# A change to a kernel

A Trainium2 kernel in raw Bass. Each change is traced through the code before it is run; then its result is given, and at the end why.

## The inputs

From the reference program:

~~~python
D_MODEL = 1024
BATCH = 1
SEQ = 256
DEPTH = 1
ATT_Q_HEADS = 8
ATT_KV_HEADS = 2
ATT_HEAD_DIM = 64
WINDOW = 128
ATT_BLOCK = 128
GLA_HEADS = 4
GLA_DK = 64
GLA_DV = 128
GLA_GATE_RANK = 16
GLA_GATE_NORMALIZER = 16.0
GLA_CHUNK = 64
N_EXPERTS = 32
TOP_K = 4
D_EXPERT = 1024
SWIGLU_LIMIT = 7.0
SWIGLU_ALPHA = 1.702
MOE_BLOCK = 128
NORM_EPS = 1e-6
ATT_WIDTH = ATT_Q_HEADS * ATT_HEAD_DIM
ATT_KV_WIDTH = ATT_KV_HEADS * ATT_HEAD_DIM
GLA_K_WIDTH = GLA_HEADS * GLA_DK
GLA_V_WIDTH = GLA_HEADS * GLA_DV
MIX_WIDTH = ATT_WIDTH + GLA_V_WIDTH
IN_SPLITS = (ATT_WIDTH, ATT_KV_WIDTH, ATT_KV_WIDTH, GLA_K_WIDTH, GLA_K_WIDTH, GLA_V_WIDTH, GLA_V_WIDTH, GLA_GATE_RANK)
IN_WIDTH = 2 * ATT_WIDTH + 2 * ATT_KV_WIDTH + 2 * GLA_K_WIDTH + 2 * GLA_V_WIDTH + GLA_GATE_RANK - ATT_WIDTH
HEAD_DIM = 64
NSA_HEADS = 4
NSA_W = NSA_HEADS * HEAD_DIM
NSA_CMP_LEN = 32
NSA_CMP_STRIDE = 16
NSA_CMP_HIDDEN = 256
NSA_SEL_BLOCK = 64
NSA_TOPN = 16
NSA_WINDOW = 512
MOBA_HEADS = 4
BIG = 1e9
def setup_inputs(seed=0):
    out = dict(first_inputs(seed))
    for name, value in second_inputs(seed + 1).items():
        if name != "x":
            out[name + "_2"] = value
    for name, value in third_inputs(seed + 2).items():
        if name != "x":
            out[name + "_3"] = value
    return out
def setup_inputs(seed=0):
    import zlib
    import numpy as np
    out = dict(_drawn_inputs(seed))
    spreads = {}
    factors = {'g_post_mix': 2.821,
     'g_post_ffn': 5.619,
     'sinks': 3.042,
     'b_mlp1': 4.62,
     'b_mlp2': 5.574,
     'c_3': 8.0,
     'w_ada_3': 8.0,
     'b_ada_3': 8.0,
     'norm1_3': 8.0,
     'norm2_3': 8.0,
     'w_in_3': 8.0,
     'w_ret_o_3': 8.0,
     'q_norm_3': 8.0,
     'kv_norm_3': 8.0,
     'w_uq_3': 8.0,
     'w_ukv_3': 8.0,
     'w_mla_o_3': 8.0,
     'w_out_3': 8.0,
     'w_grp_3': 8.0,
     'b_grp_3': 64.0,
     'w_exp_3': 8.0,
     'b_exp_3': 64.0,
     'w1_3': 8.0,
     'w3_3': 8.0,
     'w2_3': 8.0,
     'final_norm_3': 7.933}
    for name, (base, spread) in spreads.items():
        noise = np.random.default_rng([zlib.crc32(name.encode()), seed]).standard_normal(out[name].shape)
        drawn = base * np.exp(spread * noise) if base else spread * noise
        out[name] = __import__('jax').numpy.asarray(drawn.astype(out[name].dtype))
    for name, factor in factors.items():
        out[name] = (out[name] * factor).astype(out[name].dtype)
    return out
~~~

## The kernel

This version passes the check below. Parts that the changes do not touch are left out, as marked.

~~~python
from contextlib import ExitStack
import numpy as np
import concourse.bass as bass
from concourse import mybir
F32 = mybir.dt.float32
ALU = mybir.AluOpType
ACT = mybir.ActivationFunctionType
AX = mybir.AxisListType
P = 128
S = 256
NT = S // P
D = 1024
KT = D // P
E1, F1 = 32, 1024
TOP1 = 4
E3, F3, G3, PG3 = 32, 256, 4, 8
# ... lines 17 to 20 left out
SLOTS = 3
EARLY = 2
SLAB = 4096
BANK = 512
# ... lines 25 to 30 left out
C3 = 32
JOBS = 4
QUADS = E3 // JOBS
PASSES3 = QUADS + TOP3 * S // C3
SLOTS3 = JOBS * C3
# ... lines 36 to 120 left out
def build(nc, I, out, rel_scratch):
    first, end, first_slab, release = product_plan()
    landed = landed_plan()
    with ExitStack() as ctx:
# ... lines 125 to 129 left out
        X = sb("X", [P, NT, D])
        H = sb("H", [P, NT, D])
        HTY = sb("HTY", [P, SLAB])
        HT = HTY[:, 0:KT * S].rearrange("p (k s) -> p k s", k=KT)
        Y = HTY[:, KT * S:].rearrange("p (a d) -> p a d", a=NT)
        MOD = sb("MOD", [P, 6, D])
        spare = sb("spare", [P, GVSLOTS * D + 12 * S])
        GV = spare[:, 0:GVSLOTS * D].rearrange("p (v d) -> p v d", v=GVSLOTS)
        BD = spare[:, GVSLOTS * D:GVSLOTS * D + 8 * S].rearrange("p (g h s) -> p g h s", g=4, h=2)
        QL = spare[:, GVSLOTS * D + 8 * S:].rearrange("p (l c i) -> p l c i", l=len(WIDE), c=2)
# ... lines 140 to 152 left out
        wr1 = sb("wr1", [P, KT, E1])
        wr3 = sb("wr3", [P, KT, G3 + E3])
# ... lines 155 to 159 left out
        ps = ctx.enter_context(nc.psum_tensor("ps", [P, 8, BANK], F32))
        def shaped(v, shape):
            names = "abcd"[:len(shape)]
            if len(shape) == 1:
                return v
            return v.rearrange(f"p ({' '.join(names)}) -> p {' '.join(names)}",
                               **{k: s for k, s in zip(names, shape)})
        def carve(base, *shape):
            n = int(np.prod(shape))
            assert base + n <= 13312, (base, shape)
            return shaped(scr[:, base:base + n], shape)
        def borrow(base, *shape):
            n = int(np.prod(shape))
            assert D <= base and base + n <= GVSLOTS * D + 12 * S, (base, shape)
            return shaped(spare[:, base:base + n], shape)
# ... lines 175 to 179 left out
        cvec = shaped(cols[:, 0:16], (2, KT))
# ... lines 181 to 183 left out
        cmp_pe = shaped(cols[:, 32:64], (2, 16))
        csil = shaped(cols[:, 64:80], (2, KT))
# ... lines 186 to 189 left out
        att_stat = [{n: stat[:, 144 + 32 * b + 4 * i:148 + 32 * b + 4 * i]
                     for i, n in enumerate(("max", "shift", "sum", "inv", "sink"))} for b in range(2)]
# ... lines 192 to 208 left out
        m1 = {n: sem("m1_" + n) for n in (
            "counted", "listed", "masked", "pick", "pick_back", "gather", "slots_read", "turn_tokens", "gather_read", "back", "back_read",
            "up", "up_read", "glu", "sig", "hidden", "turn", "turn_read", "gates_turned", "gates_read", "down_read",
# ... lines 212 to 214 left out
        early_landed = slab_landed[SLOTS:]
        m1_landed = [sem(f"m1_landed{i}") for i in range(6)]
        m1_row_landed = sem("m1_row_landed")
        m3 = {n: sem("m3_" + n) for n in (
            "counted", "listed", "masked", "pick", "pick_back", "gather", "gather_read", "sil", "hidden", "turn",
            "turn_read", "down", "down_read", "back", "back_read", "sum", "step")}
        m3_landed = [sem(f"m3_landed{i}") for i in range(6)]
        m3_half_used = [sem(f"m3_half_used{h}") for h in range(2)]
# ... lines 223 to 236 left out
        ada_bias = [scr[0:6 * D // P, col:col + P] for col in (6144, 5120, 8192)]
# ... lines 238 to 240 left out
        places = [ring[:, i, :] for i in range(SLOTS)] + [scr[:, 9216:9216 + SLAB], MOD[:, 2:6, :].rearrange("p m d -> p (m d)")]
# ... lines 242 to 245 left out
        XG, XS, GPT = carve(0, KT, C1), carve(256, S), carve(512, S)
# ... lines 247 to 262 left out
        m1_slabs = [shaped(ring[:, j, :], (2, 2 * F1)) for j in range(3)] + [
            MOD[:, 1:5, :].rearrange("p (k m) d -> p k (m d)", k=2), shaped(HTY[:, :], (4, D)), carve(9216, 4, D)]
        flat_h = H.rearrange("p a d -> p (a d)")
        KL, KN = shaped(flat_h[:, 0:D], (len(WIDE), 2, P)), shaped(flat_h[:, D:2 * D], (len(NARROW), 2, S))
        LD = shaped(HTY[:, 0:8 * S], (2, PART, S))
        AT = shaped(flat_h[:, D:2 * D], (4, S)), shaped(HTY[:, D:D + 4 * P], (4, P))
        NP = shaped(HTY[:, 0:D], (len(NARROW) * NT, 4, P // 2))
        QB, KB, INCL = carve(10496, 2, S), shaped(HTY[:, D + 4 * P:2 * D], (2, S)), carve(11008, P).bitcast(mybir.dt.int32)
        NB = shaped(HTY[:, 0:D], (2, NT, 2, P))
# ... lines 272 to 290 left out
        RV, RG = carve(4096, NT, D), carve(6144, NT, D)
# ... lines 292 to 295 left out
        MG1, MG2 = carve(0, NT, D), MOD[:, 0:2, :]
        QNT, QPE, KNT, VV = carve(0, 8, S), carve(2048, 2, 4, S), carve(4096, 8, S), carve(9472, NT, D)
        YM = carve(0, NT, D)
        def borrow3(base, *shape):
            return borrow(GVSLOTS * D + base, *shape)
        LR, LE = borrow3(0, NT, 36), borrow3(72, NT, 36)
        GE, MASK3 = borrow3(144, NT, E3), borrow3(208, NT, E3)
        LOGITS3, CHOSEN3 = borrow3(272, NT, 49), borrow3(370, NT, 49)
        INGROUP, BEST3 = borrow3(468, NT, 38), borrow3(544, NT, 38)
        TOPG, TOPE = borrow3(620, NT, 8), borrow3(636, NT, 8)
        GSEL, GPEN = borrow3(652, NT, G3), borrow3(660, NT, G3)
        MASKED3 = borrow3(668, 3 * E3)
        EPLACE3 = borrow3(764, NT, E3)
        QCOUNT, QSTEPS, QMORE = borrow3(828, QUADS), borrow3(836, S // C3), borrow3(844, QUADS, S // C3)
        PASSED, START3 = borrow3(908, PASSES3 + 2, QUADS), borrow3(1116, PASSES3 + 2)
        OFFSET3, WORK3 = borrow3(1142, PASSES3 + 2), borrow3(1168, WORK_COLUMNS - COUNT3)
        rcur3, gcur3 = borrow3(1203, NT, JOBS), borrow3(1211, NT, JOBS)
        PICK3, PICKG3 = borrow3(1280, NT, SLOTS3), borrow3(1536, NT, SLOTS3)
        PT3, hT3 = borrow3(1792, S), borrow3(2048, 2, SLOTS3)
        sil3, aS3 = borrow3(2304, F3), borrow3(2560, F3)
# ... lines 316 to 323 stand in the diff
        for t in range(NT):
            for grp in range(2):
                unit("window", t, grp, P * (t + 1), 64)
        for t in range(NT):
            for kind in ("cmp", "sel", "win", "moba"):
                unit(kind, t, 0, NCMP if kind == "cmp" else P * (t + 1), 64)
        for t in range(NT):
            for grp in range(2):
                unit("mla", t, grp, P * (t + 1), P)
        n_window, n_nsa = 4, 8
        def bias_of(u, pair):
            kind, t, grp, nk, _ = units[u]
            if kind == "cmp":
                return BIASC[:, t, 2 * pair:2 * pair + 2, :]
            k0 = S - nk
            if kind in ("sel", "win", "moba"):
                h = (4 if kind == "moba" else 0) + 2 * pair
                return BIAS[:, h:h + 2, k0:S]
            m = window if kind == "window" else causal
            return m[:, k0:S].unsqueeze(1).to_broadcast([P, 2, nk])
# ... lines 344 to 371 left out
        def slot(s, k, n, off=0):
            return shaped(places[place(s)][:, off:off + k * n], (k, n))
# ... lines 374 to 376 left out
        def _(sp):
            at = [0]
            def slab():
                s = at[0]
                at[0] += 1
                if s >= SLOTS + EARLY:
                    sp.wait_ge(product_ready, release[s - SLOTS - (EARLY if s < 2 * SLOTS + EARLY else 0)])
                return s
            def load(s, dst, src):
                sp.dma_start(dst, src).then_inc(slab_landed[place(s)], 16)
            def column_slabs(w, bounds, view=kpn):
                for lo, hi in zip(bounds, bounds[1:]):
                    s = slab()
                    load(s, slot(s, KT, hi - lo), view(w[:, lo:hi]))
            with nc.allow_non_contiguous_dma("short vectors"):
                for dst, src in ((cvec[:, 0, :], I["c"][0].rearrange("(p k) -> p k", k=KT)),
                                 (cvec[:, 1, :], I["c_3"][0].rearrange("(p k) -> p k", k=KT)),
                                 (ada_bias[0], I["b_ada"][0].rearrange("(n c) -> n c", c=P)), (ident[:, :], I["c_ident"])):
                    sp.dma_start(dst, src).then_inc(first_landed, 16)
            sp.dma_start(X[:, :, :], I["x"][0].rearrange("(a p) n -> p a n", p=P)).then_inc(x_landed, 16)
            def ada_view(ap):
                return ap.rearrange("(p k) n -> p k n", k=KT)
            wide = list(range(0, 6 * D + 1, BANK))
# ... lines 400 to 404 left out
            def choice(position):
                return sp.value_load(work[0:1, bass.ds(position + ORDER, 1)], min_val=0, max_val=E1 - 1)
            def expert_slab(e, j, dst=None):
                if j < 4:
                    src = I["w_mlp1"][0][e][2 * P * j:2 * P * (j + 1), :].rearrange("(p k) n -> p k n", p=P)
                    sp.dma_start(m1_slabs[j] if dst is None else dst, src).then_inc(m1_landed[j], 16)
                else:
                    sp.dma_start(m1_slabs[j].rearrange("p (t k) n -> p t k n", t=2),
                                 I["w_mlp2"][0][e][BANK * (j - 4):BANK * (j - 3), :].rearrange("(t p k) n -> p t k n", t=2, p=P))\
                        .then_inc(m1_landed[j], 16)
            def expert_row(e):
                sp.dma_start(b1row[0:P:32, :], I["b_mlp1"][0][bass.ds(e, 1), :].rearrange("e (c n) -> (e c) n", c=4))\
                    .then_inc(m1_row_landed, 16)
            def next_expert(e, begin):
                through = sp.value_load(work[0:1, bass.ds(e + (THROUGH - 1), 1)], min_val=1, max_val=PASSES)
                own = choice(e)
                for j in (2, 3):
                    sp.wait_ge(m1_slab_used[j], through)
                    expert_slab(own, j)
                sp.wait_ge(m1["up"], through)
                expert_row(own)
                for j in (4, 5):
                    sp.wait_ge(m1_slab_used[j], through)
                    expert_slab(own, j)
                if begin:
                    behind = choice(e + 1)
                    for j in range(2):
                        sp.wait_ge(moved[j], e + 1)
                        expert_slab(behind, j, m1_arrivals[j])
            sp.wait_ge(mix_ready, 1)
# ... lines 435 to 437 left out
            sp.wait_ge(product_ready, end["out1"])
            for j in range(2):
                sp.dma_start(m1_slabs[j], I["w_mlp1"][0][0][2 * P * j:2 * P * (j + 1), :].rearrange("(p k) n -> p k n", p=P)).then_inc(early_landed[j], 16)
            expert_slab(0, 2)
            sp.wait_ge(h2_ready, NT)
            expert_slab(0, 3)
            expert_row(0)
            sp.wait_ge(product_ready, end["route1"])
            expert_slab(0, 4)
            sp.wait_ge(m1["counted"], 1)
            with sp.Fori(1, E1 - 1) as e:
                next_expert(e, True)
            next_expert(E1 - 1, False)
            n_passes = sp.value_load(work[0:1, 0:1], min_val=E1, max_val=PASSES)
            sp.wait_ge(m1["up"], n_passes)
# ... lines 453 to 467 left out
            load(s, slot(s, KT, 320), kpn(w3[:, 4480:4800]))
            for half in range(2):
                load(s, slot(s, KT, 64, 2560)[:, :, 32 * half:32 * half + 32],
                     kpn(w3[:, 4736 + 32 * (1 - half):4768 + 32 * (1 - half)]))
            column_slabs(w3, [4800, 5312, 5824, 6336, 6848])
            column_slabs(I["w_ret_o_3"][0], [0, 512, 1024])
            for grp in range(2):
                s = slab()
                load(s, slot(s, 3, 768), kpn(I["w_uq_3"][0][:, 768 * grp:768 * (grp + 1)]))
                pe_cols = kpn(I["w_uq_3"][0]).rearrange("p k (h c) -> p k h c", h=8)
                for half in range(2):
                    dst = shaped(places[place(s)][:, 2304:3072], (3, 4, 64))[:, :, :, 32 * half:32 * half + 32]
                    c = P + 32 * (1 - half)
                    for k in range(3):
                        load(s, dst[:, k], pe_cols[:, k, 4 * grp:4 * grp + 4, c:c + 32])
            s = slab()
            load(s, slot(s, 2, 2048), kpn(I["w_ukv_3"][0]))
            column_slabs(I["w_mla_o_3"][0], [0, 512, 1024])
            column_slabs(I["w_out_3"][0], [0, 512, 1024])
            w1 = I["w1_3"][0].rearrange("g e d f -> (g e) d f")
            w3e = I["w3_3"][0].rearrange("g e d f -> (g e) d f")
            w2 = I["w2_3"][0].rearrange("g e f d -> (g e) f d")
# ... lines 490 to 502 stand in the diff
                    expert_slab(q, j, m3_arrivals[j])
            def next_quad(q, begin, arrivals_first=False):
                through = sp.value_load(work[0:1, bass.ds(q + (THROUGH3 - 1), 1)], min_val=1, max_val=PASSES3)
                sp.wait_ge(m3_half_used[1], through)
                for j in (2, 3):
                    expert_slab(q, j)
                if arrivals_first:
                    arrivals(q + 1)
                sp.wait_ge(m3["down"], through)
                for j in (4, 5):
                    expert_slab(q, j)
                if begin and not arrivals_first:
                    arrivals(q + 1)
            sp.wait_ge(merge_ready, NT)
            for j in range(2):
                expert_slab(0, j, landed=early_landed[j])
            expert_slab(0, 2)
            sp.wait_ge(product_ready, end["out3"])
            for j in (3, 4, 5):
                expert_slab(0, j)
            sp.wait_ge(u2_ready, NT)
            expert_slab(1, 0, m3_arrivals[0])
            sp.wait_ge(product_ready, end["route3"])
            expert_slab(1, 1, m3_arrivals[1])
            sp.wait_ge(m3["counted"], 1)
            next_quad(1, True, arrivals_first=True)
            with sp.Fori(2, QUADS - 1) as q:
                next_quad(q, True)
            next_quad(QUADS - 1, False)
            for a in range(NT):
                sp.wait_ge(final_ready, a + 1)
                sp.dma_start(out[0][P * a:P * (a + 1), :], H[:, a, :]).then_inc(stored, 16)
            sp.wait_ge(stored, 16 * NT)
        @block.gpsimd
        def _(pool):
            n = [0]
            def const(dst, src, landed=consts_landed):
                n[0] += 1
                pool.dma_start(dst, src).then_inc(landed, 16)
# ... lines 542 to 549 left out
            with nc.allow_non_contiguous_dma("short vectors"):
# ... lines 551 to 554 left out
                for i, (area, value) in enumerate(((tab[32:33, :], 1.0), (ones[:, :], 1.0), (BD[:, :, :, :], 0.0),
# ... lines 556 to 558 left out
                pool.wait_ge(slab_landed[place(first_slab["in1"])], landed[first_slab["in1"]])
# ... lines 560 to 590 left out
            pool.dma_start(BIASR, bass.AP(rs.tensor, 0, [[1, P], [BANK, 8], [1, S]])).then_inc(rel_landed, 16)
            with nc.allow_non_contiguous_dma("every sixteenth distance"):
                for t in range(NT):
                    for h in range(4):
                        pool.dma_start(BIASCR[:, t, h, :], bass.AP(rs.tensor, 159 - P * t + BANK * h, [[1, P], [16, NCMP]]))\
# ... lines 596 to 604 left out
            for j in range(2):
                pool.wait_ge(early_landed[j], 16 + 16)
                pool.sem_inc(moved[j], 1)
            pool.wait_ge(m1["counted"], 1)
            with pool.Fori(1, E1) as e:
                through = pool.value_load(work[0:1, bass.ds(e + (THROUGH - 1), 1)], min_val=1, max_val=PASSES)
                for j in range(2):
                    pool.wait_ge(m1_landed[j], 16 * e)
                    pool.wait_ge(m1_slab_used[j], through)
                    pool.sem_inc(moving, 1)
                    pool.tensor_copy(m1_slabs[j], m1_arrivals[j]).then_inc(moved[j], 1)
            pool.wait_ge(m1["sum"], 1)
            pool.dma_start(cw2, I["nsa_cmp_w2_2"][0].rearrange("a (c p) n -> p a c n", p=P)).then_inc(block2_params_landed, 16)
            pool.dma_start(pww, kpn(I["conv_pw_w_2"][0])).then_inc(block2_params_landed, 16)
            pool.dma_start(convrow, I["conv_dw_w_2"][0]).then_inc(block2_params_landed, 16)
            for kv in range(2):
                pool.dma_start(cmp_b1[kv], I["nsa_cmp_b1_2"][0][kv:kv + 1, :]).then_inc(block2_params_landed, 16)
            pool.dma_start(ada_bias[1], I["b_ada_3"][0].rearrange("(n c) -> n c", c=P)).then_inc(block2_params_landed, 16)
            for area in (BD, KN):
                pool.memset(area, 0.0).then_inc(zeros_again, 1)
            for v in range(4, 8):
                vector(v)
            pool.wait_ge(mix_ready, 2)
            pool.dma_start(ada_bias[2], I["b_ada_3"][0].rearrange("(n c) -> n c", c=P)).then_inc(tables_landed, 16)
            pool.dma_start(decay, I["c_decay"].rearrange("p (h s) -> p h s", h=4)).then_inc(tables_landed, 16)
            pool.dma_start(ropes, I["c_ropes"].rearrange("p (h s) -> p h s", h=4)).then_inc(tables_landed, 16)
# ... lines 631 to 643 stand in the diff
        @block.tensor
        def _(pe):
            done = [0]
            def bank():
                if done[0] >= PBANKS:
                    pe.wait_ge(product_free, done[0] - PBANKS + 1)
                return ps[:, done[0] % PBANKS, :]
            def close(mm):
                mm.then_inc(product_ready, 1)
                done[0] += 1
            def weights(s):
                pe.wait_ge(slab_landed[place(s)], landed[s])
            def mm_k(o, lhs, rhs, nk, begin=True, end=True):
                for k in range(nk):
                    mm = pe.matmul(o, lhs(k), rhs(k), start=begin and k == 0, stop=end and k == nk - 1)
                return mm
            def turn(src, ready=None, tiles=range(NT)):
                for a in tiles:
                    if ready is not None:
# ... lines 663 to 669 left out
            def tokens(rhs, width, lhs=HT, nk=KT, tiles=range(NT)):
                if width * NT <= BANK:
                    b = bank()
                    for a in range(NT):
                        mm = mm_k(b[:, a * width:(a + 1) * width], lambda k: lhs[:, k, P * a:P * (a + 1)], rhs, nk)
                    close(mm)
                else:
                    for a in tiles:
                        b = bank()
                        close(mm_k(b[:, 0:width], lambda k: lhs[:, k, P * a:P * (a + 1)], rhs, nk))
            def features(cols_of, rhs=HT, nk=KT, m=P):
                b = bank()
                for i, c in enumerate(cols_of):
                    if isinstance(c, tuple):
# ... lines 684 to 687 left out
                    else:
                        mm = mm_k(b[0:m, S * i:S * (i + 1)], c, lambda k: rhs[:, k, :], nk)
# ... lines 690 to 694 left out
            def wide_stage(name, lhs=HT, width=BANK):
                n_slabs = next(len(per_slab) for stage, per_slab, _ in STAGES if stage == name)
                for i in range(n_slabs):
                    s = first_slab[name] + i
                    weights(s)
                    w = slot(s, KT, BANK)
                    tokens(lambda k: w[:, k, :], BANK, lhs)
            def wide_by_tile(name, lhs=HT):
# ... lines 703 to 705 left out
                for a in range(NT):
                    for i in range(2):
                        w = slot(s + i, KT, BANK)
# ... lines 709 to 712 left out
            def mod_parts(s, j, i, bias=None):
                weights(s)
                w = slot(s, KT, BANK)
                b = bank()
                for k in range(KT):
# ... lines 718 to 848 left out
            turn(H, h1_ready)
# ... lines 850 to 852 left out
            w = slot(s, KT, BANK)
# ... lines 854 to 856 left out
            w = slot(s + 1, KT, BANK)
# ... lines 858 to 861 left out
            w2 = slot(s + 2, KT, BANK)
            features([col(w2, 0), col(w2, P)])
            tokens(lambda k: w2[:, k, S:2 * S], S)
            weights(s + 3)
            w3 = slot(s + 3, KT, BANK)
# ... lines 867 to 869 left out
            w4 = slot(s + 4, KT, 272)
# ... lines 871 to 917 left out
            turn(H, h2_ready)
# ... lines 919 to 943 left out
            def gather(n):
                pe.wait_ge(m1["pick"], n + 1)
                if not (isinstance(n, int) and n == 0):
                    pe.wait_ge(m1["gather_read"], n)
                for a in range(NT):
                    for q in range(STRIPS1):
                        mm = pe.matmul(ps[C1 * q:C1 * (q + 1), 3, 0:S], PICK[:, a, :], H[:, a, S * q:S * (q + 1)],
# ... lines 951 to 963 left out
            def up(n, e):
                if not (isinstance(n, int) and n == 0):
# ... lines 966 to 982 left out
            def turn_hidden(n):
                pe.wait_ge(m1["hidden"], n + 1)
                pe.wait_ge(m1["back_read"], n + 1)
# ... lines 986 to 1009 left out
            def expert_of(n):
                return pe.value_load(work[0:1, bass.ds(n + OF_PASS, 1)], min_val=0, max_val=E1 - 1)
            def expert_pass(n, e):
                pe.wait_ge(m1["gather_read"], n + 1)
                up(n, e)
                if isinstance(n, int):
# ... lines 1016 to 1045 left out
            w = slot(s, KT, BANK)
# ... lines 1047 to 1051 left out
            w1 = slot(s + 1, KT, 396)
            features([twice(w1, 0)])
            tokens(lambda k: w1[:, k, 64:140], 76)
            features([col(w1, 140), col(w1, 268)])
            for i in range(4):
                weights(s + 2 + i)
                wi = slot(s + 2 + i, KT, BANK)
# ... lines 1059 to 1087 left out
            for half in range(2):
                mm = mm_k(b[64 * half:64 * half + 64, 0:NCMP], lambda k: cw2[:, 0, k, :], lambda k: CHID[:, 0, k, :], 2)
            close(mm)
            b = bank()
            close(mm_k(b[0:NCMP, 0:64], lambda k: CHID[:, 1, k, :], lambda k: cw2[:, 1, k, :], 2))
# ... lines 1093 to 1132 left out
            for i in range(8):
                s = first_slab["ff1"] + i
                weights(s)
                w = slot(s, KT, BANK)
# ... lines 1137 to 1146 left out
            turn(H, u1_ready)
            pe.wait_ge(product_free, end["u1T"])
            s = first_slab["in3"]
            for i in range(9):
                weights(s + i)
                w = slot(s + i, KT, BANK if i < 8 else 384)
# ... lines 1153 to 1158 left out
            w = slot(s + 9, KT, 320)
            wx = slot(s + 9, KT, 64, 2560)
# ... lines 1161 to 1173 left out
            for h in range(4):
                if h >= 2:
                    pe.wait_ge(ret_decayed, h - 1)
                for kt in range(NT):
                    o = ps[:, 4 + h % 2, 0:S] if kt == 0 else ps[:, 4 + h % 2, S:S + P]
                    mm = mm_k(o, lambda c: RK[:, 2 * h + c, P * kt:P * (kt + 1)], lambda c: RQ[:, 2 * h + c, P * kt:S], 2)
# ... lines 1180 to 1200 left out
            for grp in range(2):
# ... lines 1202 to 1204 left out
                wx = shaped(places[place(s)][:, 2304:3072], (3, 4, 64))
# ... lines 1206 to 1223 left out
            turn(H, merge_ready)
            pe.wait_ge(product_free, end["mergeT"])
            wide_by_tile("out3")
            turn(H, u2_ready)
            pe.wait_ge(product_free, end["u2T"])
            tokens(lambda k: wr3[:, k, :], G3 + E3)
            pe.wait_ge(product_free, end["route3"])
            for a in range(NT):
                for half in range(2):
                    pe.matmul(sum_bank(a, half), ident[:, :], X[:, a, BANK * half:BANK * (half + 1)], start=True, stop=False,
                              skip_group_check=True)
            pe.wait_ge(m3["masked"], 1)
            b = bank()
            for a in range(NT):
                pe.matmul(b[:, E3 * a:E3 * (a + 1)], tri[:, :], MASK3[:, a, :], start=True, stop=a == 0)
                if a == 1:
                    pe.matmul(b[:, E3:2 * E3], ones[:, 0:P], MASK3[:, 0, :], start=False, stop=True)
            for a in range(NT):
                mm = pe.matmul(b[:, 2 * E3:3 * E3], ones[:, 0:P], MASK3[:, a, :], start=a == 0, stop=a == 1)
            close(mm)
            def gather(n):
                pe.wait_ge(m3["pick"], n + 1)
                if not (isinstance(n, int) and n <= 1):
# ... lines 1247 to 1253 stand in the diff
                if h == 0:
                    pe.wait_ge(m3["gather_read"], 2 * n + 2)
                for j in (2 * h, 2 * h + 1):
# ... lines 1257 to 1268 stand in the diff
                pe.wait_ge(m3["down_read"], n + 1)
                for a in range(NT):
                    for half in range(2):
                        mm = pe.matmul(sum_bank(a, half), PT3[:, P * a:P * (a + 1)], YS3[:, BANK * half:BANK * (half + 1)],
                                       start=False, stop=last, skip_group_check=True)
                    if last:
                        mm.then_inc(m3["sum"], 1)
            def turn_hidden(n):
                pe.wait_ge(m3["hidden"], n + 1)
                for c in range(2):
                    mm = pe.transpose(ps[:, 1, P * c:P * (c + 1)], aS3[:, c:F3:2], ident[:, :])
                mm.then_inc(m3["turn"], 1)
            def back(n):
                pe.wait_ge(m3["pick_back"], n + 1)
                pe.wait_ge(m3["turn_read"], n + 1)
                for a in range(NT):
                    mm = pe.transpose(ps[:, 1, S + P * a:S + P * (a + 1)], PICKG3[:, a, :], ident[:, :])
# ... lines 1286 to 1297 stand in the diff
                if first:
                    up(n, q, 1)
                    gather(n + 1)
                else:
                    gather(n + 1)
                    up(n, q, 1)
                    scatter(n - 1)
                turn_hidden(n)
                back(n)
                down(n, q)
            gather(0)
            quad_pass(0, 0, first=True)
            pe.wait_ge(m3["listed"], 1)
            n_passes = pe.value_load(work[0:1, COUNT3:COUNT3 + 1], min_val=QUADS, max_val=PASSES3)
            with pe.Fori(1, n_passes) as n:
                quad_pass(n, pe.value_load(work[0:1, bass.ds(n + QUAD_OF, 1)], min_val=0, max_val=QUADS - 1))
            scatter(n_passes - 1, last=True)
        @block.scalar
        def _(act):
            done = [0]
# ... lines 1318 to 1328 left out
            def read(dst, src, func=ACT.Copy, **kw):
                act.activation(dst, src, func, **kw).then_inc(product_free, 1)
# ... lines 1331 to 1341 left out
            def wide(dst, func=ACT.Copy):
                for i in range(2):
                    for a in range(NT):
                        b = product()
                        read(dst[:, a, BANK * i:BANK * (i + 1)], b, func)
            def wide_by_tile(dst, roots_of_tile):
                for a in range(NT):
                    for i in range(2):
                        b = product()
                        read(dst[:, a, BANK * i:BANK * (i + 1)], b)
# ... lines 1352 to 1357 left out
            def modulation(j, i):
                read(ada_quarters[j], product()[:, 0:P])
                read(MOD.rearrange("p m d -> p (m d)")[:, BANK * i:BANK * (i + 1)], product())
# ... lines 1361 to 1402 left out
            def linear_outputs(dst, dv):
                for a in range(NT):
                    read(dst[:, a, :], product()[:, 0:4 * dv])
            def log_sigmoid_part(dst, src):
                step(act.activation(dst, src, ACT.Abs))
                step(act.activation(dst, dst, ACT.Exp, scale=-1.0))
                act.activation(dst, dst, ACT.Ln, bias=1.0).then_inc(loglog_ready, 1)
# ... lines 1410 to 1412 left out
            for x in range(5):
                if x < 4:
                    read(ada_halves[x % 2], product()[:, 0:P])
                if x >= 1:
                    i = first_gains[x - 1]
                    read(MOD.rearrange("p m d -> p (m d)")[:, BANK * i:BANK * (i + 1)], product())
# ... lines 1419 to 1467 left out
            wide_by_tile(H, 2)
# ... lines 1469 to 1476 left out
            def gathered(n):
                if not (isinstance(n, int) and n == 0):
# ... lines 1479 to 1482 left out
            def way_back(n):
                act.wait_ge(m1["back"], n + 1)
                act.activation(GPT, ps[:, 2, S:2 * S], ACT.Copy).then_inc(m1["back_read"], 1)
# ... lines 1486 to 1564 left out
            def mod_row(i):
                read(MOD.rearrange("p m d -> p (m d)")[:, BANK * i:BANK * (i + 1)], product())
# ... lines 1567 to 1576 left out
            for a in range(NT):
                for i in range(2):
                    read(H[:, a, BANK * i:BANK * (i + 1)], product())
# ... lines 1580 to 1590 left out
            for i in range(8):
                read(H[:, :, P * i:P * (i + 1)], two(product(), P))
# ... lines 1593 to 1618 left out
            wide(H)
# ... lines 1620 to 1626 left out
                for j in range(2):
                    read(QPE[:, j, 2 * grp:2 * grp + 2, :], two(product()))
            for j in range(4):
                read(KNT[:, 2 * j:2 * j + 2, :], two(product()))
            wide(VV)
            attention(n_window + n_nsa, len(units))
            turned()
            wide_by_tile(YM, 0)
            turned()
            wide_by_tile(H, 1)
            turned()
            read(LR[:, :, :], two(product(), G3 + E3))
            act.wait_ge(route_shift, 2)
            act.activation(LE[:, :, :], LE[:, :, :], ACT.Exp).then_inc(route_exp, 1)
            read(MASKED3[:, :], product()[:, 0:3 * E3])
            def gathered(n):
                if not (isinstance(n, int) and n == 0):
                    act.wait_ge(m3_half_used[1], n)
                for half in range(2):
                    act.wait_ge(m3["gather"], 2 * n + half + 1)
# ... lines 1647 to 1653 stand in the diff
                act.activation(hT3[:, :, :], two(ps[:, 1, :], P), ACT.Copy).then_inc(m3["turn_read"], 1)
            def way_back(n):
                act.wait_ge(m3["back"], n + 1)
                act.activation(PT3, ps[:, 1, S:2 * S], ACT.Copy).then_inc(m3["back_read"], 1)
            def quad_pass(n):
                gate(n)
                turned_hidden(n)
                gathered(n + 1)
                way_back(n)
            gathered(0)
            quad_pass(0)
            act.wait_ge(m3["listed"], 1)
            n_passes = act.value_load(work[0:1, COUNT3:COUNT3 + 1], min_val=QUADS, max_val=PASSES3)
            with act.Fori(1, n_passes) as n:
                quad_pass(n)
            for a in range(NT):
                act.wait_ge(m3["sum"], a + 1)
                step(act.activation(Y[:, a, :].rearrange("p (c n) -> p c n", c=2), ps[:, 4 + 2 * a:6 + 2 * a, :], ACT.Square,
                                    scale=1.0 / 32.0, accum_out=var[:, a:a + 1]))
                act.activation(std[:, a:a + 1], var[:, a:a + 1], ACT.Sqrt, bias=small_eps).then_inc(out_root, 1)
        @block.vector
        def _(dve):
# ... lines 1676 to 1682 left out
            def tell(ins, signal, value):
                ins.then_inc(signal, 1)
                dve.wait_ge(signal, value)
# ... lines 1686 to 1710 left out
            def gain_scale(scale):
                m = MOD[:, scale, :]
                vector_done(dve.scalar_tensor_tensor(m, m, 1.0, vector(), ALU.add, ALU.mult))
            def gain_gate(gate):
                vector_done(dve.tensor_tensor(MOD[:, gate, :], MOD[:, gate, :], vector(), ALU.mult))
            def rms_modulate_tile(src, shift, scale, ready, a):
                moments(src[:, a, :], a)
                inverse_roots(1, 1e-6, square=True, first=a)
                step(dve.scalar_tensor_tensor(H[:, a, :], src[:, a, :], rstd[:, a:a + 1], MOD[:, scale, :], ALU.mult, ALU.mult))
                tell(dve.tensor_tensor(H[:, a, :], H[:, a, :], MOD[:, shift, :], ALU.add), ready, a + 1)
            def add_gated_norm_tile(src, gate, a):
                moments(src[:, a, :], a)
                inverse_roots(1, 1e-6, square=True, first=a)
                step(dve.scalar_tensor_tensor(src[:, a, :], src[:, a, :], rstd[:, a:a + 1], MOD[:, gate, :], ALU.mult, ALU.mult))
                step(dve.tensor_tensor(X[:, a, :], X[:, a, :], src[:, a, :], ALU.add))
            def add_gated_tile(src, gate, a):
                step(dve.tensor_tensor(src[:, a, :], src[:, a, :], MOD[:, gate, :], ALU.mult))
                step(dve.tensor_tensor(X[:, a, :], X[:, a, :], src[:, a, :], ALU.add))
            def add_gated_norm(src, gate, semaphore, value):
# ... lines 1730 to 1733 left out
                for a in range(NT):
                    step(dve.scalar_tensor_tensor(src[:, a, :], src[:, a, :], rstd[:, a:a + 1], MOD[:, gate, :], ALU.mult, ALU.mult))
                    step(dve.tensor_tensor(X[:, a, :], X[:, a, :], src[:, a, :], ALU.add))
            def center_scale(dst, src, i):
                step(dve.tensor_scalar(dst, src, moment[:, 2 * i:2 * i + 1], rstd[:, i:i + 1], ALU.subtract, ALU.mult))
# ... lines 1739 to 1770 left out
            def finish(u):
# ... lines 1772 to 1785 left out
                dst = Y[:, t, at:at + 4 * width].rearrange("p (h d) -> p h d", h=4)
                add = kind in ("sel", "win")
                tell(dve.tensor_tensor(ONSA if add else dst, o, st["inv"].unsqueeze(2).to_broadcast([P, 4, width]), ALU.mult),
                     att["out_read"], u + 1)
                if add:
                    step(dve.tensor_tensor(dst, dst, ONSA, ALU.add))
# ... lines 1792 to 1798 left out
            def spans(n, cum):
                for i, m in enumerate(LEVELS_OF[n]):
# ... lines 1801 to 1805 left out
            def weigh_spans(n, q, k):
                dve.wait_ge(lin["span_exp"], n + 1)
                for i, m in enumerate(LEVELS_OF[n]):
# ... lines 1809 to 1831 left out
            def merge(n, products):
                dve.wait_ge(product_free, products)
                tmp = lin_tiles[n]["tmp"]
                for tile in range(NT):
# ... lines 1836 to 1843 left out
                    for i, m in enumerate(NARROW):
# ... lines 1845 to 1882 left out
            for a in range(NT):
                step(dve.scalar_tensor_tensor(H[:, a, :], X[:, a, :], rstd[:, a:a + 1], MOD[:, 1, :], ALU.mult, ALU.mult))
            dve.wait_ge(product_free, end["ada1a"])
            for a in range(NT):
                tell(dve.tensor_tensor(H[:, a, :], H[:, a, :], MOD[:, 0, :], ALU.add), h1_ready, a + 1)
# ... lines 1888 to 1917 left out
            for a in range(NT):
                dve.wait_ge(product_free, end["out1"] - 2 * (NT - 1 - a))
                add_gated_norm_tile(H, 2, a)
# ... lines 1921 to 1933 left out
            def pick(e, offset, n, astep):
                astep(dve.tensor_copy(gcur.unsqueeze(2), GT[:, :, bass.ds(e, 1)]))
                astep(dve.tensor_scalar(rcur.unsqueeze(2), EPLACE[:, :, bass.ds(e, 1)], offset, None, ALU.subtract))
# ... lines 1937 to 1998 left out
            def activation(n, astep):
# ... lines 2000 to 2004 left out
                tell(dve.scalar_tensor_tensor(aS, lin1, 1.0, sig, ALU.add, ALU.mult), m1["hidden"], n + 1)
# ... lines 2006 to 2009 left out
            def expert_of(n):
                return dve.value_load(work[0:1, n + OF_CHOICE:n + OF_CHOICE + 1] if isinstance(n, int) else work[0:1, bass.ds(n + OF_CHOICE, 1)],
                                      min_val=0, max_val=E1 - 1)
            def expert_pass(n):
# ... lines 2014 to 2019 left out
                if not (isinstance(n, int) and n == 0):
                    dve.wait_ge(m1["back"], n)
                    pick_back(n)
                pick(expert_of(n + 1), OFFSET1[:, n + 1:n + 2] if isinstance(n, int) else OFFSET1[:, bass.ds(n + 1, 1)], n + 1, astep)
# ... lines 2024 to 2087 left out
            add_layer_norm(H, (end["out2"] - 4, end["out2"] - 2), lambda a: dve.sem_inc(y2_ready, 1))
# ... lines 2089 to 2093 left out
            add_layer_norm(H, (end["ff2"], end["ff2"]), lambda a: rms_modulate_tile(X, 0, 1, u1_ready, a))
            dve.wait_ge(tables_landed, 48)
            for i, r in enumerate((RQ, RK)):
# ... lines 2097 to 2138 left out
            tell(dve.tensor_tensor(H[:, :, :], H[:, :, :], MG1[:, :, :], ALU.mult), ret_gated, 1)
# ... lines 2140 to 2146 left out
            for a in range(NT):
                dve.wait_ge(product_free, end["mlao"] - 2 * (NT - 1 - a))
                step(dve.tensor_tensor(YM[:, a, :], YM[:, a, :], MG2[:, a, :], ALU.mult))
                tell(dve.tensor_tensor(H[:, a, :], H[:, a, :], YM[:, a, :], ALU.add), merge_ready, a + 1)
            gain_scale(4)
            for a in range(NT):
                dve.wait_ge(product_free, end["out3"] - 2 * (NT - 1 - a))
                add_gated_tile(H, 2, a)
# ... lines 2155 to 2184 left out
            def pick(first_expert, offset, n, astep):
                astep(dve.tensor_copy(gcur3, GE[:, :, bass.ds(first_expert, JOBS)]))
                astep(dve.tensor_scalar(rcur3, EPLACE3[:, :, bass.ds(first_expert, JOBS)], offset, None, ALU.subtract))
                shape = [P, NT * JOBS, C3]
                tell(dve.tensor_tensor(PICK3.rearrange("p a (t c) -> p (a t) c", t=JOBS), iota[:, 0:C3].unsqueeze(1).to_broadcast(shape),
                                       rcur3.rearrange("p a t -> p (a t)").unsqueeze(2).to_broadcast(shape), ALU.is_equal),
                     m3["pick"], n + 1)
            def pick_back(n):
                shape = [P, NT * JOBS, C3]
                tell(dve.tensor_tensor(PICKG3.rearrange("p a (t c) -> p (a t) c", t=JOBS), PICK3.rearrange("p a (t c) -> p (a t) c", t=JOBS),
                                       gcur3.rearrange("p a t -> p (a t)").unsqueeze(2).to_broadcast(shape), ALU.mult),
                     m3["pick_back"], n + 1)
            shape = [P, NT * JOBS, C3]
            step(dve.tensor_copy(rcur3, EPLACE3[:, :, 0:JOBS]))
            tell(dve.tensor_tensor(PICK3.rearrange("p a (t c) -> p (a t) c", t=JOBS), iota[:, 0:C3].unsqueeze(1).to_broadcast(shape),
                                   rcur3.rearrange("p a t -> p (a t)").unsqueeze(2).to_broadcast(shape), ALU.is_equal), m3["pick"], 1)
            through3 = WORK3[:, 1:1 + QUADS]
            step(dve.tensor_reduce(QCOUNT, count.rearrange("p (q t) -> p q t", t=JOBS), AX.X, ALU.max))
            step(dve.tensor_scalar(QSTEPS, iota[:, 0:S // C3], float(C3), None, ALU.mult))
            step(dve.tensor_tensor(QMORE, QCOUNT.unsqueeze(2).to_broadcast([P, QUADS, S // C3]),
                                   QSTEPS.unsqueeze(1).to_broadcast([P, QUADS, S // C3]), ALU.is_gt))
# ... lines 2206 to 2220 left out
            step(dve.tensor_scalar(OFFSET3, OFFSET3, float(C3), None, ALU.mult))
            dve.wait_ge(route_exp, 2)
            GSUM = moment[:, 0:8]
            step(dve.tensor_tensor(GE, LE[:, :, G3:], MASK3, ALU.mult))
            step(dve.tensor_reduce(GSUM[:, 0:NT], LE[:, :, 0:G3], AX.X, ALU.add))
            step(dve.tensor_reduce(GSUM[:, NT:2 * NT], GE, AX.X, ALU.add))
            step(dve.tensor_tensor(GSUM[:, 2 * NT:3 * NT], GSUM[:, 0:NT], GSUM[:, NT:2 * NT], ALU.mult))
            step(dve.reciprocal(GSUM[:, 3 * NT:4 * NT], GSUM[:, 2 * NT:3 * NT]))
            step(dve.tensor_tensor(GE, GE, GSUM[:, 3 * NT:4 * NT].unsqueeze(2).to_broadcast([P, NT, E3]), ALU.mult))
            step(dve.tensor_copy(gcur3, GE[:, :, 0:JOBS]))
            pick_back(0)
            def quad_of(n):
                return dve.value_load(work[0:1, n + QUAD_OF:n + QUAD_OF + 1] if isinstance(n, int) else work[0:1, bass.ds(n + QUAD_OF, 1)],
                                      min_val=0, max_val=QUADS - 1)
            dve.wait_ge(m3["gather"], 2)
            pick(JOBS * quad_of(1), OFFSET3[:, 1:2], 1, step)
            def quad_pass(n):
                own = [0]
                def astep(ins):
                    own[0] += 1
# ... lines 2241 to 2247 stand in the diff
                     n + 2, astep)
                dve.wait_ge(m3["down"], n + 1)
                tell(dve.tensor_tensor(YS3, ps[:, 2:4, :].rearrange("p b n -> p (b n)"), MOD[:, 5, :], ALU.mult), m3["down_read"], n + 1)
                assert own[0] == QUAD_STEPS, own[0]
            quad_pass(0)
            n_passes = dve.value_load(work[0:1, COUNT3:COUNT3 + 1], min_val=QUADS, max_val=PASSES3)
            with dve.Fori(1, n_passes) as n:
                quad_pass(n)
            g = vector()
            for a in range(NT):
                dve.wait_ge(out_root, a + 1)
                step(dve.reciprocal(rstd[:, a:a + 1], std[:, a:a + 1]))
                tell(dve.scalar_tensor_tensor(H[:, a, :], ps[:, 4 + 2 * a:6 + 2 * a, :].rearrange("p b n -> p (b n)"), rstd[:, a:a + 1], g,
                                              ALU.mult, ALU.mult), final_ready, a + 1)
OUT_SHAPE = (1, S, D)
def kernel(**inputs):
    import concourse.bacc as _bacc
    from concourse.bass_utils import run_bass_kernel_spmd as _run
    nc = _bacc.Bacc("TRN2", target_bir_lowering=False, num_devices=1)
# ... lines 2267 to 2276 left out
~~~

## The check

Each version is built for the chip and then run in the instruction-level simulator with its race detector on. The run must end, and the outputs must be finite and agree with the reference within bounds. A version can fail by a data race, a semaphore race, a deadlock, NaN or inf, wrong values, a read of memory that it has not written, or a refusal by the build. The simulator fills memory that was never written with NaN and refuses most reads of bytes that still belong to an earlier tile.

## Change 1, to the kernel above

~~~diff
--- before.py
+++ after.py
@@ -316,8 +316,8 @@
         flat_bias = BIAS.rearrange("p h s -> p (h s)")
         XG3, YS3 = shaped(flat_bias[:, 0:D], (KT, SLOTS3)), flat_bias[:, D:2 * D]
         m3_slabs = [scr[:, 0:SLAB], scr[:, SLAB:2 * SLAB], scr[:, 9216:9216 + SLAB]] + [ring[:, i, :] for i in range(SLOTS)]
-        m3_slabs = [shaped(v, (2, 2, 4, F3)) for v in m3_slabs[0:4]] + [shaped(v, (JOBS, D)) for v in m3_slabs[4:]]
-        m3_arrivals = [shaped(v, (2, 2, 4, F3)) for v in (MOD[:, 1:5, :].rearrange("p m d -> p (m d)"), HTY)]
+        m3_slabs = [shaped(v, (2, KT, F3)) for v in m3_slabs[0:4]] + [shaped(v, (2, 2, D)) for v in m3_slabs[4:]]
+        m3_arrivals = [shaped(v, (2, KT, F3)) for v in (MOD[:, 1:5, :].rearrange("p m d -> p (m d)"), HTY)]
         units = []
         def unit(kind, tile, group, nk, width):
             units.append((kind, tile, group, nk, width))
@@ -490,13 +490,8 @@
             def expert_slab(q, j, dst=None, landed=None):
                 dst = m3_slabs[j] if dst is None else dst
                 landed = m3_landed[j] if landed is None else landed
-                if j < 4:
-                    k0, first_expert = 2 * BANK // 2 * (j // 2), JOBS * q + 2 * (j % 2)
-                    for x, w in enumerate((w1, w3e)):
-                        sp.dma_start(dst[:, :, x], w[bass.ds(first_expert, 2)][:, k0:k0 + BANK, :].rearrange("e (p k) n -> p e k n", p=P))\
-                            .then_inc(landed, 16)
-                else:
-                    sp.dma_start(dst, w2.rearrange("(q e) (p c) n -> c q p e n", e=JOBS, c=2)[j - 4][bass.ds(q, 1)].rearrange("q p e n -> (q p) e n"))                        .then_inc(landed, 16)
+                w, rows_each = ((w1, KT), (w3e, KT), (w2, 2))[j // 2]
+                sp.dma_start(dst, w[bass.ds(JOBS * q + 2 * (j % 2), 2)].rearrange("e (p k) n -> p e k n", k=rows_each)).then_inc(landed, 16)
             def arrivals(q):
                 for j in range(2):
                     sp.wait_ge(moved[j], q + E1)
@@ -631,13 +626,13 @@
             for v in range(8, 11):
                 vector(v)
             for j in range(2):
-                pool.wait_ge(early_landed[j], 32 + 32)
+                pool.wait_ge(early_landed[j], 32 + 16)
                 pool.sem_inc(moved[j], 1)
             pool.wait_ge(m3["counted"], 1)
             with pool.Fori(1, QUADS) as q:
                 through = pool.value_load(work[0:1, bass.ds(q + (THROUGH3 - 1), 1)], min_val=1, max_val=PASSES3)
                 for j in range(2):
-                    pool.wait_ge(m3_landed[j], 32 * q)
+                    pool.wait_ge(m3_landed[j], 16 * q)
                     pool.wait_ge(m3_half_used[0], through)
                     pool.sem_inc(moving, 1)
                     pool.tensor_copy(m3_slabs[j], m3_arrivals[j]).then_inc(moved[j], 1)
@@ -1247,7 +1242,7 @@
                     pe.wait_ge(m3["down_read"], n - 1)
                 for half in range(2):
                     for k in range(4):
-                        mm = mm_k(ps[:, 2 + half, P * k:P * (k + 1)], lambda a: H[:, a, BANK * half + k:BANK * (half + 1):4],
+                        mm = mm_k(ps[:, 2 + half, P * k:P * (k + 1)], lambda a: H[:, a, 4 * half + k:D:KT],
                                   lambda a: PICK3[:, a, :], NT)
                     mm.then_inc(m3["gather"], 1)
             def up(n, q, h):
@@ -1257,12 +1252,13 @@
                     if j < 2:
                         pe.wait_ge(moved[j], q + (1 + E1))
                     else:
-                        pe.wait_ge(m3_landed[j], 32 * q + 32)
-                for i in range(4):
+                        pe.wait_ge(m3_landed[j], 16 * q + 16)
+                if h == 1 and not (isinstance(n, int) and n == 0):
+                    pe.wait_ge(m3["back_read"], n)
+                for k in range(KT):
                     for t in range(JOBS):
-                        mm = pe.matmul(ps[32 * t:32 * (t + 1), 0, :].rearrange("p (x f) -> p x f", x=2),
-                                       XG3[:, 4 * h + i, C3 * t:C3 * (t + 1)], m3_slabs[2 * h + t // 2][:, t % 2, :, i, :],
-                                       start=h + i == 0, stop=h + i == 4)
+                        mm = pe.matmul(ps[32 * t:32 * (t + 1), h, 0:F3], XG3[:, k, C3 * t:C3 * (t + 1)],
+                                       m3_slabs[2 * h + t // 2][:, t % 2, k, :], start=k == 0, stop=k == KT - 1)
                 mm.then_inc(m3_half_used[h], 1)
             def scatter(n, last=False):
                 pe.wait_ge(m3["back_read"], n + 1)
@@ -1286,12 +1282,13 @@
                 mm.then_inc(m3["back"], 1)
             def down(n, q):
                 pe.wait_ge(m3["gather_read"], 2 * n + 4)
+                for j in (4, 5):
+                    pe.wait_ge(m3_landed[j], 16 * q + 16)
                 for c in range(2):
-                    pe.wait_ge(m3_landed[4 + c], 16 * q + 16)
                     for half in range(2):
                         for t in range(JOBS):
                             mm = pe.matmul(ps[32 * t:32 * (t + 1), 2 + half, :], hT3[:, c, C3 * t:C3 * (t + 1)],
-                                           m3_slabs[4 + c][:, t, BANK * half:BANK * (half + 1)], start=c == 0, stop=c == 1)
+                                           m3_slabs[4 + t // 2][:, t % 2, c, BANK * half:BANK * (half + 1)], start=c == 0, stop=c == 1)
                 mm.then_inc(m3["down"], 1)
             def quad_pass(n, q, first=False):
                 up(n, q, 0)
@@ -1647,7 +1644,7 @@
                     act.activation(XG3[:, 4 * half:4 * half + 4, :], ps[:, 2 + half, :].rearrange("p (k c) -> p k c", k=4),
                                    ACT.Copy).then_inc(m3["gather_read"], 1)
             def gate(n):
-                act.wait_ge(m3_half_used[1], n + 1)
+                act.wait_ge(m3_half_used[0], n + 1)
                 act.activation(sil3, ps[:, 0, 0:F3], ACT.Silu).then_inc(m3["sil"], 1)
             def turned_hidden(n):
                 act.wait_ge(m3["turn"], n + 1)
@@ -2241,7 +2238,8 @@
                     ins.then_inc(m3["step"], 1)
                     dve.wait_ge(m3["step"], QUAD_STEPS * n + own[0])
                 dve.wait_ge(m3["sil"], n + 1)
-                tell(dve.tensor_tensor(aS3, ps[:, 0, F3:2 * F3], sil3, ALU.mult), m3["hidden"], n + 1)
+                dve.wait_ge(m3_half_used[1], n + 1)
+                tell(dve.tensor_tensor(aS3, ps[:, 1, 0:F3], sil3, ALU.mult), m3["hidden"], n + 1)
                 dve.wait_ge(m3["back"], n + 1)
                 pick_back(n + 1)
                 pick(JOBS * quad_of(n + 2), OFFSET3[:, n + 2:n + 3] if isinstance(n, int) else OFFSET3[:, bass.ds(n + 2, 1)],
~~~

### Trace

1. Hunks in order.
- Shapes: `m3_slabs[0:4]` and `m3_arrivals` become (2, KT, F3); slabs 4, 5 become (2, 2, D).
- `expert_slab`: one DMA per slab; `w1` to slabs 0, 1, `w3e` to 2, 3, `w2` to 4, 5; `m3_landed`, `early_landed`.
- Pool: `early_landed` wait 48, `m3_landed` wait `16 * q`.
- `gather`: H columns `4 * half + k:D:KT` into banks 2, 3.
- `up`: landed wait `16 * q + 16`, new `back_read` wait, half h writes bank h, columns 0:F3.
- `down`: waits for slabs 4 and 5 first, new slab index.
- `gate`: waits on `m3_half_used[0]`, reads bank 0.
- DVE `quad_pass`: new `m3_half_used[1]` wait, reads `ps[:, 1, 0:F3]`.

2. Shapes and DMA. 2 × 8 × 256 = 4096 = SLAB and 2 × 2 × 1024 = 4096; no space grows. For j < 4 the source is [128, 2, 8, 256] with row d = 8p + k; for j = 4, 5 it is [128, 2, 2, 1024] with row f = 2p + c. Experts are 4q + 2(j % 2) and the next one, at most 31 for q = 7. Last dims are contiguous, dtype is unchanged, so a plain copy from SP is legal.

3. Layout. `H[:, a, 4 * half + k:D:KT]` gives 128 columns d = 8p + 4·half + k. `gathered` copies them to `XG3[:, 4 * half + k, :]`, so `XG3[p, K]` holds feature 8p + K, as slab row `[p, e, K]` does. `up` takes job t from slab 2h + t // 2, entry t % 2: expert 4q + t, `w1` for h = 0 (silu side, as x = 0 before), `w3e` for h = 1. `turn_hidden` transposes `aS3[:, c:F3:2]`, so `hT3[p, c]` is f = 2p + c, matching `m3_slabs[4 + t // 2][:, t % 2, c, ...]`. Values agree.

4. Landing counts. `early_landed[j]` stood at 32 before this block (the first block waits `16 + 16`); the old code added two DMAs (64), the new adds one: 48. `m3_landed[0]` and `[1]` get 16 per arrival from q = 1: 16 at q = 1, 112 at q = 7, equal to `16 * q`. The next arrival waits `moved[j] >= q + E1`, so one is in flight per semaphore. Slabs 2 to 5: 16 after quad 0, 32 after quad 1, 128 after quad 7, equal to `16 * q + 16`. Each reload waits `m3_half_used[1]` or `m3["down"]` of the previous quad. Counts hold.

5. Slab reuse. Slabs 0, 1 are read only by `up(n, q, 0)`, and Pool overwrites them after `m3_half_used[0] >= through`. Slabs 2, 3 are read only by h = 1 and reloaded after `m3_half_used[1] >= through`. Both of 4, 5 are read throughout `down`, which now waits for both, and they reload after `m3["down"]`. The Trainium skill, PSUM — Partial Sum Buffer, states that matmuls start and complete in program order, so the increment on the last `mm` covers the group.

6. XG3. Both halves now read all eight k. `pe.wait_ge(m3["gather_read"], 2 * n + 2)` at h == 0 covers both copies (2 at n = 0, 4 at n = 1). `gathered(n + 1)` overwrites it after `m3_half_used[1] >= n + 1`, which follows both halves on PE.

7. Bank 0. Is `up(n + 1, q, 0)` ordered after `gate(n)` reads the bank? `sil` n+1 → DVE multiply → `hidden` n+1 → `turn_hidden(n)` waits → `up(n + 1, q, 0)` later on PE. Closed by `pe.wait_ge(m3["hidden"], n + 1)`. For n = 0 the rotating product banks: `gather(0)` waits `pick` 1, which needs `EPLACE3` from the last product; those lines are left out. While ACT reads bank 0, PE writes banks 1 to 3 and 4 to 7 only.

8. Bank 1, users in pass n: `up(n, q, 1)` writes 0:256, DVE reads 0:256, `turn_hidden` writes 0:256, ACT reads 0:256 into `hT3`, `back` writes 256:512, ACT reads 256:512 into `PT3`. The same skill page states that two engines on one bank and quadrant collide even on disjoint columns, so each pair is tested by bank.
- Previous ACT reads against `up(n, q, 1)`: `pe.wait_ge(m3["back_read"], n)` needs `way_back(n - 1)` finished (1 at n = 1, 5 at n = 5). The `hT3` read of n−1 was already awaited by `back(n - 1)` through `turn_read` n.
- `up` to DVE: `dve.wait_ge(m3_half_used[1], n + 1)`.
- DVE read to `turn_hidden`: `hidden` n+1 rides on that very multiply.
- `turn_hidden` to ACT: `turn` n+1; DVE finished earlier, so ACT and DVE do not overlap.
- ACT read to `back`: `turn_read` n+1; `back` to `way_back`: `back` n+1.
- n = 0 skips the wait: no pass precedes it. The last product (the counts) may sit in bank 1; PBANKS is left out, but `up(0, 0, 0)` waits `gather_read` 2, and `gathered(0)` follows `read(MASKED3...)` on ACT, with `pick` 1 also upstream of `gather(0)`.

9. Accumulation flags. In bank h each t writes quadrant t with `start=k == 0`; groups in different quadrants of a bank are independent, so four groups of eight accumulate cleanly. The following transposes into bank 1 come after the DVE read, and the next `up` restarts with `start`. Output is 256 fp32 columns, within a bank. The multiply has one PSUM input, `ps[:, 1, 0:F3]`, and one SBUF input, both from partition 0, all 128 partitions written by the four jobs.

10. Deadlock? PE pass n ≥ 1: `up` h=0, `gather(n + 1)`, `up` h=1 waiting `back_read` n. ACT pass n−1 ends with `gathered(n)` and `way_back(n - 1)`, which need `m3_half_used[1]` n, `gather` 2n+2 and `back` n, all given by PE in pass n−1. `gather(n + 1)` needs `pick` n+2 from DVE pass n−1, which waits `sil` n, `m3_half_used[1]` n and `back` n, also earlier. `scatter(n - 1)` already waits for the same `back_read` value one step later. No cycle.

11. The earlier `gate`. It overwrites `sil3`, read by the multiply of pass n−1; `m3_half_used[0]` n+1 comes after `turn_hidden(n - 1)` waited `hidden` n. `aS3` is rewritten after `m3_half_used[1]` n+1, later on PE than the transposes that read it. Each `m3_half_used[h]` has one incrementer, PE. The DVE change adds or removes no `astep`, so `own[0]` still equals `QUAD_STEPS`.

12. Weighing. Layouts, counts, flags and orderings all close on printed lines. The riskiest new access is the write of `up(n, q, 1)` into bank 1 against ACT's `way_back(n - 1)` read, closed by `pe.wait_ge(m3["back_read"], n)`. A residual race on the first pass through left-out lines ranks next, then a build refusal of the dynamic DMA. The forecast is a pass.

Verdict before the run: it passes the check (chance of passing: 88 in 100).

### Result

The version passed the check. It also gave the right result on a Trainium2 chip.

## Why change 1 passed

A near version failed with a data race:

~~~text
PsumBankConflict: PSUM bank conflict (core 0): Activation READ(ps) and the earlier PE WRITE(ps) both use PSUM bank 0, partitions 0-31, and nothing orders them: the earlier instruction is PE instruction #6788 and engine Activation is only synchronized with PE instructions through #6779.
Prior Instruction I-4958 :  PE Matmult out=[dt.float32@ps_set+256:[[4096, 32], [1, 256]]] in=[dt.float32@scr_set+9728:[[13312, 128], [1, 256]], dt.float32@BIAS_set+256:[[2048, 128], [1, 32]]] start_tensor_calc=False stop_tensor_calc=False tile_size=(128, 32) tile_position=(0, 0) 
[cut]
~~~

From that version to this one:

~~~diff
--- before.py
+++ after.py
@@ -1254,7 +1254,9 @@
                     else:
                         pe.wait_ge(m3_landed[j], 16 * q + 16)
+                if h == 1 and not (isinstance(n, int) and n == 0):
+                    pe.wait_ge(m3["back_read"], n)
                 for k in range(KT):
                     for t in range(JOBS):
-                        mm = pe.matmul(ps[32 * t:32 * (t + 1), 0, F3 * h:F3 * (h + 1)], XG3[:, k, C3 * t:C3 * (t + 1)],
+                        mm = pe.matmul(ps[32 * t:32 * (t + 1), h, 0:F3], XG3[:, k, C3 * t:C3 * (t + 1)],
                                        m3_slabs[2 * h + t // 2][:, t % 2, k, :], start=k == 0, stop=k == KT - 1)
                 mm.then_inc(m3_half_used[h], 1)
@@ -2238,5 +2240,5 @@
                 dve.wait_ge(m3["sil"], n + 1)
                 dve.wait_ge(m3_half_used[1], n + 1)
-                tell(dve.tensor_tensor(aS3, ps[:, 0, F3:2 * F3], sil3, ALU.mult), m3["hidden"], n + 1)
+                tell(dve.tensor_tensor(aS3, ps[:, 1, 0:F3], sil3, ALU.mult), m3["hidden"], n + 1)
                 dve.wait_ge(m3["back"], n + 1)
                 pick_back(n + 1)
~~~

The change moves `gate` forward: `act.wait_ge(m3_half_used[0], n + 1)` lets the Silu read of `ps[:, 0, 0:F3]` start while PE still runs `up(n, q, 1)`. The rule, from the Trainium skill, PSUM — Partial Sum Buffer: two engines on one bank and quadrant at once collide, even on disjoint columns.

The near version wrote half h to `ps[32 * t:32 * (t + 1), 0, F3 * h:F3 * (h + 1)]`, so h = 1 wrote columns 256 to 511 of bank 0. The message shows this: matmul I-4958 writes `ps_set+256`, partitions 0-31, and Activation is synchronized with PE only through #6779, short of #6788. Its operand `scr_set+9728` lies in `m3_slabs[2]` (9216 + 2 × 256), which only h = 1 reads. The message is cut before it names the read; in the printed code of a pass, Activation reads bank 0 only in `gate`.

The passing version writes `ps[32 * t:32 * (t + 1), h, 0:F3]`. Bank 0 then takes only h = 0, which the wait covers, and the multiply reads `ps[:, 1, 0:F3]` after `dve.wait_ge(m3_half_used[1], n + 1)`.

Bank 1 is also read by `way_back(n - 1)`; `pe.wait_ge(m3["back_read"], n)` orders the new write after that read. The near version lacked this wait, but its `up` did not write bank 1; no run is shown that writes bank 1 without it. Before the change, `gate` waited on `m3_half_used[1]`, which covered both halves in bank 0.

The trace in hindsight. Steps 7 and 8 decided it: bank 0 has no PE writer during the read in `gate`, and each pair on bank 1 has a wait. One claim is false: step 12 says that all orderings close on printed lines, which does not hold for the first pass. Step 7 rested, for n = 0, on left-out lines (the writer of `EPLACE3`). The clean run settles that first-pass doubt for the race detector, and the build accepted the dynamic DMA. Step 12 ranked the bank 1 write riskiest; the near run failed on bank 0 instead, which step 7 had closed.

To carry over. When a ScalarE or VectorE read of PSUM is released by an earlier semaphore, list every matmul that PE can issue after that increment without being ordered after the read (by its own wait or a chain of waits), and check that none writes the same bank and quadrant, whatever the columns. When an output moves to another bank, check that its write waits for that bank's last reader from the previous pass.
